# A change to a kernel

A Trainium2 kernel in Tile. Each change is traced through the code before it is run; then its result is given, and at the end why.

## The inputs

From the reference program:

~~~python
D_MODEL = 1024
BATCH = 1
SEQ = 1024
DEPTH = 2
DEC_BATCH = 8
DEC_SEQ = 8
PAST_LEN = 1024
PAGE_SIZE = 128
N_META = 16
N_EVEN = (DEPTH + 1) // 2
N_ODD = DEPTH // 2
D_SSM = D_MODEL // 2
SSM_GROUP = 16
N_SSM_GROUPS = D_SSM // SSM_GROUP
SSM_STATE = 64
HEAD_DIM = 64
N_Q_HEADS = (D_MODEL // 2) // HEAD_DIM
N_KV_HEADS = 2
GQ = N_Q_HEADS // N_KV_HEADS
D_Q = N_Q_HEADS * HEAD_DIM
D_KV = N_KV_HEADS * HEAD_DIM
D_IN_MIX = D_SSM + D_Q + 2 * D_KV
D_OUT_MIX = D_SSM + D_Q
WINDOW = 128
BLOCK = 128
N_BUCKETS = 32
MAX_DISTANCE = 128
CONV_DIM = D_MODEL
CONV_WIDTH = 31
D_FF = 2816
FFN_CONV_WIDTH = 3
EPS = 1e-6
NEG_INF = -1e30
kernel_name = 'hybrid_s5_swa_conformer_decode_step'
_first_inputs = setup_inputs
_narrow_inputs = setup_inputs
~~~

The reference program's inputs, by name, type and shape:

~~~text
x_prompt: float32 [1, 1024, 1024]
x_sample: float32 [8, 8, 1024]
state_ssm_re: float32 [1, 8, 32, 64]
state_ssm_im: float32 [1, 8, 32, 64]
cache_swa_k: float32 [1, 8, 128, 2, 64]
cache_swa_v: float32 [1, 8, 128, 2, 64]
state_conv: float32 [1, 8, 30, 1024]
state_ffn: float32 [2, 8, 2, 2816]
meta_tokens: float32 [16, 1024]
g_mix: float32 [2, 1024]
g_ffn: float32 [2, 1024]
g_final: float32 [1024]
w_in_mix: float32 [1, 1024, 1280]
ssm_lambda_re: float32 [1, 32, 64]
ssm_lambda_im: float32 [1, 32, 64]
ssm_log_step: float32 [1, 32]
ssm_b_re: float32 [1, 32, 64, 16]
ssm_b_im: float32 [1, 32, 64, 16]
ssm_c_re: float32 [1, 32, 16, 64]
ssm_c_im: float32 [1, 32, 16, 64]
ssm_d: float32 [1, 512]
ssm_w_glu: float32 [1, 512, 512]
ssm_b_glu: float32 [1, 512]
rel_bias: float32 [32, 8]
attn_sinks: float32 [1, 8]
w_out_mix: float32 [1, 1024, 1024]
conv_w_pw1: float32 [1, 1024, 2048]
conv_w_dw: float32 [1, 31, 1024]
conv_b_dw: float32 [1, 1024]
conv_ln_g: float32 [1, 1024]
conv_ln_b: float32 [1, 1024]
conv_w_pw2: float32 [1, 1024, 1024]
ffn_w_up: float32 [2, 1024, 5632]
ffn_w_conv: float32 [2, 3, 2816]
ffn_b_conv: float32 [2, 2816]
ffn_w_down: float32 [2, 2816, 1024]
~~~

## The kernel

This version passes the check below. Parts that the changes do not touch are left out, as marked.

~~~python
import math
from contextlib import ExitStack
import numpy as np
import concourse.bass as bass
import concourse.tile as tile
from concourse import mybir
from concourse._compat import with_exitstack
from concourse.masks import make_identity
F32 = mybir.dt.float32
F32R = mybir.dt.float32r
AF = mybir.ActivationFunctionType
OP = mybir.AluOpType
# ... lines 13 to 15 left out
P = 128
D = 1024
KT = D // P
# ... lines 19 to 30 left out
NK = 138
NKP = 130
GROUPS = (6, 6, 5, 5)
NRAW = 4
NSPL = 5
# ... lines 36 to 44 stand in the diff
        self.n = n
        self.c = n // 2
        self.np = np_
        self.col0 = col0
        self.toks = [0, 128, 256, 384, n - 128]
class Weights:
    def __init__(self, nk, dma):
        self.nk = nk
        self.dma = dma
        n = -(-nk // 4)
        size = -(-nk // n)
        self.cuts = [(i * size, min(size, nk - i * size)) for i in range(n)]
# ... lines 57 to 62 left out
class Pair:
    def __init__(self, a, b):
        self.units = [a, b]
class Unit:
    def __init__(self, w, act, s, epi):
        self.w = w
        self.act = act
        self.s = s
        self.epi = epi
def dap(t, off, dims):
    return bass.AP(tensor=t.tensor, offset=t.offset + off, ap=dims)
class Trunk:
    def __init__(self, ctx, tc, a, o, stop=None, dbg=None):
        self.ctx, self.tc, self.nc = ctx, tc, tc.nc
        self.a, self.o = a, o
        self.A = Stream("A", 528, 528, 0)
# ... lines 79 to 84 stand in the diff
        tc, ctx = self.tc, self.ctx
        mk = lambda name, bufs=1, **k: ctx.enter_context(
            tc.tile_pool(name=name, bufs=bufs, reuse_waits="tile", **k))
        self.dram = ctx.enter_context(tc.tile_pool(name="dram", bufs=1, space=DRAM))
        self.psu = ctx.enter_context(tc.tile_pool(name="psu", bufs=3, space=PSUM))
        self.psb = ctx.enter_context(tc.tile_pool(name="psb", bufs=2, space=PSUM))
# ... lines 91 to 94 left out
        self.wraw = mk("wraw", NRAW)
# ... lines 96 to 98 left out
        f = lambda name, shape: self.dram.tile(shape, F32, name=name, tag=name)
        self.uD = f("uD", [512, 8 * NK])
        self.mD = f("mD", [P, 32 * P])
# ... lines 102 to 104 left out
        self.yD = f("yD", [512, 8 * NK])
# ... lines 106 to 108 left out
        self.bD = f("bD", [8, P, 384])
    def right(self, name, bufs=1):
        return self.tc.alloc_tile_pool(name=name, bufs=bufs, side="right", reuse_waits="tile")
    def t_tile(self, cols=600, name="tt"):
        while self.later and self.nt - min(x[1] for x in self.later) > NT - 3:
            self.tick()
        self.nt += 1
        return self.tr.tile([P, 600], F32, tag="t", name=name)[:, :cols]
    def small(self, shape, name="sm"):
        return self.tiny.tile(shape, F32, tag="s", name=name, padded_shape=[P, 16])
    def bank(self, name="bk"):
        return self.psb.tile([P, 512], F32, tag="b", name=name)
    def xtile(self, s, k):
        return (self.xA if s is self.A else self.xB)[:, k, :]
    def actpair(self, kind, k, n, rows=P):
        hi = self.act.tile([P, 576], F32R, tag=f"{kind}{k}h", name=f"{kind}{k}h")
        lo = self.act.tile([P, 576], F32R, tag=f"{kind}{k}l", name=f"{kind}{k}l")
        return hi[:, :n], lo[:, :n]
    def chain(self, *stages, mark=None):
        mark = self.nt if mark is None else mark
# ... lines 129 to 153 left out
    def wblock(self, w2d, r0, nk, c0):
        def dma(raw, k0, n):
            r = r0 + k0 * P
            self.nc.sync.dma_start(raw[:, :n, :], w2d[r:r + n * P, c0:c0 + P].rearrange("(k p) m -> p k m", p=P))
        return Weights(nk, dma)
# ... lines 159 to 166 left out
    def wblock_oattn(self, m):
        w = self.a["w_out_mix"][0]
        def dma(raw, k0, n):
            for h in range(2):
                r0 = 512 + h * 256
                self.nc.sync.dma_start(raw[h * HD:(h + 1) * HD, :4, :],
                                       w[r0:r0 + 256, m * P:(m + 1) * P].rearrange("(k p) m -> p k m", p=HD))
        return Weights(4, dma)
# ... lines 175 to 187 left out
            raw = self.wraw.tile([P, 4, P], F32, tag="raw", name="raw")
# ... lines 189 to 212 left out
    def mm(self, units):
# ... lines 214 to 222 left out
        nk = units[0].w.nk
# ... lines 224 to 241 left out
    def pump(self):
        self.tick()
        for ent in list(self.bg):
            ent[2] += 0.5 * ent[1]
            while ent[2] >= 1:
                ent[2] -= 1
                try:
                    next(ent[0])
                except StopIteration:
                    self.bg.remove(ent)
                    break
    def add_bg(self, gen, rate=1.0):
        self.bg.append([gen, rate, 0.0])
# ... lines 255 to 272 left out
        ps = self.psu.tile([P, 2, 512], F32, tag="u", name="psum_s")
# ... lines 274 to 280 left out
        ps = self.psu.tile([P, 2, 512], F32, tag="u", name="psum_r")
# ... lines 282 to 299 left out
    def sq_acc(self, s, m, st):
        nc = self.nc
        if m == 0:
            st["acc"] = self.tr.tile([P, 576], F32, tag=f"acc{s.name}", name="acc", bufs=1)[:, :s.n]
# ... lines 304 to 308 left out
    def norm(self, s, gcol, kind, st, wait=4):
        for _ in range(wait):
# ... lines 311 to 313 left out
        for _ in range(5):
# ... lines 315 to 320 left out
    def start_norm(self, s, gname, g0, kind, st):
        st["h"] = []
        self.add_bg(self.norm(s, self.pc[gname] + g0, kind, st), 2)
    def epi_res(self, s, m, st=None):
        def epi(ps):
            nc = self.nc
            x = self.xtile(s, m)
            nc.vector.tensor_tensor(x.rearrange("p (a b) -> p a b", a=2), ps[:, :, :s.c],
                                    x.rearrange("p (a b) -> p a b", a=2), op=OP.add)
            if st is not None:
                self.chain(lambda: None, lambda: self.sq_acc(s, m, st))
        return epi
    def constants(self):
# ... lines 334 to 337 left out
        self.pt = c.tile([P, 512], F32, name="pt", tag="pt")
# ... lines 339 to 346 left out
    def load_x(self, s):
        nc, a = self.nc, self.a
        xp, xs, meta = a["x_prompt"][0], a["x_sample"].rearrange("b t d -> (b t) d"), a["meta_tokens"]
        kind = "a" if s is self.A else "y"
# ... lines 351 to 366 left out
    def take_x(self, s, wait):
# ... lines 368 to 373 left out
        rows = self.xrow
        ssq = self.const.tile([P, 2, 5], F32, name="ssq" + s.name, tag="ssq" + s.name)
        for t, off in enumerate(s.toks):
            lo = 512 if t == 4 else off
            hi = min(off + P, s.n)
            for hf in range(2):
                v = rows[2 * t + hf]
                junk = self.t_tile(512, "junk")
                nc.scalar.activation(junk, v, AF.Square, accum_out=ssq[:, hf, t:t + 1])
                ps = self.bank("xps") if s is self.B else self.psu.tile([P, 2, 512], F32, tag="u", name="xps")[:, hf]
# ... lines 384 to 392 left out
        for _ in range(wait):
# ... lines 394 to 397 left out
        out = self.h0A if s is self.A else self.h0B
        for k in range(KT):
            self.make_h(s, R, self.pc["g_mix"], "a" if s is self.A else "y", k, out)
            yield
    def load_params(self):
        nc, a = self.nc, self.a
        rows = [("g_mix", 16), ("g_ffn", 16), ("g_final", 8), ("ssm_b_glu", 4), ("ssm_d", 4),
                ("ffn_b_conv", 44), ("conv_b_dw", 8), ("conv_ln_g", 8), ("conv_ln_b", 8),
                ("ffn_w_conv", 132), ("conv_w_dw", 248)]
        self.pc = {}
# ... lines 408 to 410 left out
        for name, n in rows:
            self.pc[name] = r
            done = 0
            while done < n:
                take = min(n - done, P - r % P)
                nc.gpsimd.dma_start(self.pst[r % P:r % P + take, r // P, :],
                                    dap(a[name], done * P, [[P, take], [1, P]]))
# ... lines 418 to 433 stand in the diff
        if s is self.A:
            return self.xa.tile([P, KT, 552], F32, name="xA", tag="xA")
        return self.xb.tile([P, KT, 576], F32, name="xB", tag="xB")
    def spill(self, s):
        t, d = (self.xA, self.xaD) if s is self.A else (self.xB, self.xbD)
        self.nc.sync.dma_start(d.rearrange("p (k n) -> p k n", k=KT), t)
    def reload(self, s):
        t = self.area(s)[:, :, :s.n]
        d = self.xaD if s is self.A else self.xbD
        for h in range(2):
            self.nc.sync.dma_start(t[:, 4 * h:4 * h + 4], d.rearrange("p (k n) -> p k n", k=KT)[:, 4 * h:4 * h + 4])
        if s is self.A:
            self.xA = t
        else:
            self.xB = t
# ... lines 449 to 475 left out
    def prep_loads(self):
        nc, a, pp = self.nc, self.a, self.prep
        self.bt = pp.tile([P, 2, 16, 16], F32, name="bt", tag="bt")
        self.prow = pp.tile([P, 2, 4, 9, 16], F32, name="rows", tag="ee").rearrange("p a b c d -> p (a b c d)")[:16]
        rows = self.prow[:, :3 * P + 2]
# ... lines 481 to 497 left out
    def s5_prep1(self):
# ... lines 499 to 501 left out
        rows = self.prow
        V.tensor_copy(rows[:, 2 * P:3 * P].rearrange("p (g q) -> p g q", g=2),
                      rows[:, 3 * P:3 * P + 2].unsqueeze(2).to_broadcast([16, 2, 64]))
        ps = self.bank("psp")
# ... lines 506 to 510 left out
        lr, li, ls, dt, th, t1, t2, nn, dec, cs, sn, cre, cim, ar, ai, den = (pl[:, i, :] for i in range(16))
# ... lines 512 to 541 left out
        V.tensor_tensor(t1, ar, lr, op=OP.mult)
        V.tensor_tensor(t2, ai, li, op=OP.mult)
        V.tensor_tensor(t1, t1, t2, op=OP.add)
        V.tensor_tensor(cre, t1, den, op=OP.mult)
        yield
        V.tensor_tensor(t1, ai, lr, op=OP.mult)
        V.tensor_tensor(t2, ar, li, op=OP.mult)
        V.tensor_tensor(t1, t1, t2, op=OP.subtract)
        V.tensor_tensor(cim, t1, den, op=OP.mult)
        yield
    def s5_rot(self):
# ... lines 553 to 578 left out
        for _ in range(3):
# ... lines 580 to 598 left out
        for j in range(4):
            g4 = slice(4 * j, 4 * j + 4)
            tt = pp.tile([P, 2, 4, 9, 16], F32, name="tj", tag="tj")
            t1 = tz[:, 0:576].rearrange("p (g q b) -> p g q b", g=4, q=9)
# ... lines 603 to 611 left out
    def s5_prep(self):
# ... lines 613 to 658 left out
        ps = self.bank("psh")
# ... lines 660 to 664 left out
        for j in range(4):
# ... lines 666 to 683 left out
            y1 = self.t_tile(512, "y1").rearrange("p (g s c) -> p g s c", g=4, s=8)
            y2 = self.t_tile(512, "y2").rearrange("p (g s c) -> p g s c", g=4, s=8)
# ... lines 686 to 699 left out
            z = self.t_tile(240, "kz")
            V.memset(z[:, 0:112], 0.0)
            nc.scalar.copy(z[:, 112:240], ps[:, 0:P])
            dcol = self.pc["ssm_d"] + j
            V.scalar_tensor_tensor(z[:, 112:128], mask16, self.pt[:, dcol:dcol + 1], z[:, 112:128],
                                   op0=OP.mult, op1=OP.add)
            for s in range(8):
                nc.sync.dma_start(dap(self.mD, s * 16 * 4096 + 8 * j * P, [[P, 8], [4096, 16], [1, P]]),
                                  z[:, 112 - 16 * s:240 - 16 * s])
            yield
            for ri in range(2):
# ... lines 711 to 714 left out
                xf = self.t_tile(512, "xf")
                nc.scalar.copy(xf, ps)
                nc.sync.dma_start(dap(self.xfD, ri * 16 * P + 4 * j * P, [[32 * P, P], [1, 512]]), xf)
                yield
    def s5_main(self, gA):
# ... lines 720 to 750 stand in the diff
            for ri, ps in ((0, pr), (1, pi)):
                for gl in range(2):
                    for g2 in range(2):
                        nc.tensor.matmul(ps[g2 * 64:(g2 + 1) * 64, gl * NK:(gl + 1) * NK],
                                         xf[:, ri, gl, g2 * 64:(g2 + 1) * 64], u[:, 2 * gl + g2, :],
                                         start=True, stop=True)
            vr = pr[:, :2 * NK].rearrange("p (g k) -> p g k", g=2)
            vi = pi[:, :2 * NK].rearrange("p (g k) -> p g k", g=2)
            co, si = T[:, 0, :, 1:NKP + 1], T[:, 1, :, 1:NKP + 1]
            t1 = self.t_tile(2 * NKP, "t1").rearrange("p (g k) -> p g k", g=2)
            t2 = self.t_tile(2 * NKP, "t2").rearrange("p (g k) -> p g k", g=2)
            V.tensor_tensor(X[:, 0], vr[:, :, :NKP], co, op=OP.mult)
            V.tensor_tensor(t2, vr[:, :, :NKP], si, op=OP.mult)
            V.tensor_tensor(X[:, 1], vi[:, :, :NKP], co, op=OP.mult)
            V.tensor_tensor(t1, vi[:, :, :NKP], si, op=OP.mult)
            nc.scalar.copy(self.xs[:, 0, 2 * i:2 * i + 2, :], vr[:, :, NKP:NK])
            nc.scalar.copy(self.xs[:, 1, 2 * i:2 * i + 2, :], vi[:, :, NKP:NK])
            V.tensor_tensor(X[:, 1], X[:, 1], t2, op=OP.subtract)
            V.tensor_tensor(X[:, 0], X[:, 0], t1, op=OP.add)
        def stage2(i):
            T, X, H = t_(i), x_(i), h_(i)
            g0 = 2 * i
            for ri in range(2):
                for gl in range(2):
                    V.tensor_tensor_scan(X[:, ri, gl], self.r8[:, g0 + gl:g0 + gl + 1].to_broadcast([P, NKP]),
                                         X[:, ri, gl], 0.0, op0=OP.mult, op1=OP.add)
            t1 = self.t_tile(2 * NKP, "d1").rearrange("p (g k) -> p g k", g=2)
            t2 = self.t_tile(2 * NKP, "d2").rearrange("p (g k) -> p g k", g=2)
            co, si = T[:, 0, :, 1:NKP + 1], T[:, 1, :, 1:NKP + 1]
            hr, hi = H[:, 0, :, 1:NKP + 1], H[:, 1, :, 1:NKP + 1]
            V.memset(H[:, :, :, 0:1], 0.0)
            V.tensor_tensor(hr, co, X[:, 0], op=OP.mult)
            V.tensor_tensor(t2, si, X[:, 0], op=OP.mult)
            V.tensor_tensor(hi, co, X[:, 1], op=OP.mult)
            V.tensor_tensor(t1, si, X[:, 1], op=OP.mult)
            V.tensor_tensor(hi, hi, t2, op=OP.add)
            V.tensor_tensor(hr, hr, t1, op=OP.subtract)
            V.tensor_copy(self.hf[:, :, g0:g0 + 2], H[:, :, :, NKP])
            for ri in range(2):
                V.tensor_copy(H[:, ri, :, NKP:NK], self.h0[:, ri, :, g0:g0 + 2].rearrange("p b g -> p g b"))
        def stage3(i, g2, ys):
            u, m1, E, H = u_(i), m_(i), e_(i), h_(i)
# ... lines 793 to 810 left out
        for _ in range(4):
# ... lines 812 to 815 left out
        for i in range(10):
# ... lines 817 to 820 left out
            if i < 8:
                stage1(i)
                load(i + 2, xf_, self.xfD, P)
                yield
            if i >= 2:
                ys = self.t_tile(4 * NK, "ys").rearrange("p (g k) -> p g k", g=4)
# ... lines 827 to 829 left out
            if i >= 2:
                load_u(i + 2)
                load_m(i)
                load(i, e_, self.eD, P)
# ... lines 834 to 837 left out
            if i in (4, 6, 8):
                while self.nq < 4:
                    yield
                yr = self.s5_read(self.A, i // 2 - 2, "a", 0)
            if i in (5, 7, 9):
                self.s5_gelu(self.A, yr, i // 2 - 2, "a", 0, gA)
                yield
        yr = self.s5_read(self.A, 3, "a", 0)
        hs = self.t_tile(256, "hs").rearrange("p (r b g) -> p r b g", r=2, b=8)
        w = self.t_tile(256, "hw").rearrange("p (r b g) -> p r b g", r=2, b=8)
# ... lines 848 to 854 left out
        for _ in range(3):
            yield
        self.s5_gelu(self.A, yr, 3, "a", 0, gA)
        yield
        ps = self.bank("sps")
# ... lines 860 to 862 left out
        so = self.t_tile(512, "so")
        nc.scalar.copy(so[:, :256], ps[:, :256])
        nc.scalar.copy(so[:16, 256:512], ps[:16, 256:512])
# ... lines 866 to 872 stand in the diff
        y = y.rearrange("p (t k) -> p t k", t=8)
        self.nc.sync.dma_start(y, dap(self.yD, j * P * 8 * NK + s.col0 // 8, [[8 * NK, P], [NK, 8], [1, kk]]))
        return y
    def s5_gelu(self, s, y, j, kind, k0, out):
        nc = self.nc
        gt = self.t_tile(s.n, "gt")
        nc.scalar.activation(gt.rearrange("p (k t) -> p k t", t=8), y.rearrange("p t k -> p k t"),
                             AF.Gelu_apprx_tanh)
        hi, lo = self.actpair(kind, k0 + j, s.n)
# ... lines 882 to 906 stand in the diff
                             start=True, stop=True)
# ... lines 908 to 920 stand in the diff
            t = self.t_tile(s.n, "qst")
            self.nc.scalar.copy(t.rearrange("p (a b) -> p a b", a=2), ps[:, :, :s.c])
            self.nc.sync.dma_start(self.qD[j, :, s.col0:s.col0 + s.n], t)
# ... lines 924 to 928 left out
    def epi_v(self, s):
        def epi(ps):
            t = self.t_tile(s.n, "vst")
            self.chain(lambda: self.nc.scalar.copy(t.rearrange("p (a b) -> p a b", a=2), ps[:, :, :s.c]),
                       lambda: None, lambda: self.v_rows(s, t))
# ... lines 934 to 940 stand in the diff
            nc.tensor.transpose(ps[:, b * P:(b + 1) * P], vt[:, off + b * P:off + (b + 1) * P], self.ident)
        vtok = ap.tile([P, 4, P], F32, name="v" + s.name, tag="v" + s.name)
        nc.scalar.copy(vtok.rearrange("p a b -> p (a b)"), ps)
        if s is self.A:
# ... lines 945 to 953 left out
    def softmax_rows(self, pt, nq, nh, nk, sink, nsink):
        nc = self.nc
        V = nc.vector
        mx = self.small([P, 4], "mx")[:nq, :nh]
        V.tensor_reduce(mx, pt, axis=AX.X, op=OP.max)
        nm = self.small([P, 4], "nm")[:nq, :nh]
        V.scalar_tensor_tensor(nm, mx, -1.0, nsink[:nq], op0=OP.mult, op1=OP.min)
        es = self.small([P, 4], "es")[:nq, :nh]
        V.tensor_tensor(es, sink[:nq], nm, op=OP.add)
        sm = self.small([P, 4], "smx")[:nq, :nh]
        for h in range(nh):
            nc.scalar.activation(pt[:, h, :], pt[:, h, :], AF.Exp, bias=nm[:, h:h + 1], accum_out=sm[:, h:h + 1])
        nc.scalar.activation(es, es, AF.Exp)
        return sm, es
    def softmax_fin(self, pt, nh, sm, es):
        V = self.nc.vector
        V.tensor_tensor(sm, sm, es, op=OP.add)
        V.reciprocal(sm, sm)
        for h in range(nh):
# ... lines 973 to 986 stand in the diff
        for _ in range(4):
            yield
        n = len(todo)
        for i in range(n + 2):
            if i >= 2:
                (c0, nq, kc0, nk, bcol, vsegs, oc), kv = todo[i - 2]
                d = live[i - 2]
                d["PT"] = []
                for k, (vt, ko, m) in enumerate(vsegs):
                    ps = self.bank("tps")
# ... lines 997 to 1003 stand in the diff
            if 0 <= i - 1 < n:
                d = live[i - 1]
                self.softmax_fin(d["P"], 4, *d["s"])
                yield
            if i < n:
# ... lines 1009 to 1015 stand in the diff
                    for hh in range(2):
                        nc.tensor.matmul(v[:, hh, :], q[hs, 2 * pr + hh, :], self.kT[hs, kc0:kc0 + nk],
                                         start=True, stop=True)
                    h0 = 4 * kv + 2 * pr
                    V.scalar_tensor_tensor(pt[:, 2 * pr:2 * pr + 2, :], v, HD ** -0.5,
                                           self.bias[:nq, h0:h0 + 2, bcol:bcol + nk], op0=OP.mult, op1=OP.add)
                    if pr == 0:
                        yield
                sl = slice(4 * kv, 4 * kv + 4)
                sm, es = self.softmax_rows(pt, nq, 4, nk, self.sink[:, sl], self.nsink[:, sl])
                live[i] = {"P": pt, "s": (sm, es)}
                if kv == 0:
                    load_q(i // 2 + 1)
                yield
            if i >= 2:
                (c0, nq, kc0, nk, bcol, vsegs, oc), kv = todo[i - 2]
                hs = slice(64 * kv, 64 * kv + 64)
                d = live.pop(i - 2)
                ps = self.bank("ops")
                v = ps.rearrange("p (h k) -> p h k", h=4)[hs, :, :nq]
                for k, (vt, ko, m) in enumerate(vsegs):
                    nc.tensor.matmul(v, vt[:m, hs], d["PT"][k], start=(k == 0), stop=(k == len(vsegs) - 1))
# ... lines 1038 to 1045 stand in the diff
        for b in range(1, 4):
            c0 = 16 + b * P
            tasks.append((c0, P, c0 - P, 256, 0, [(vA[:, b - 1], 0, P), (vA[:, b], P, P)], c0))
        yield from self.attn_blocks(tasks, at)
        yield from self.split_at(self.A, st, "a", 4)
    def split_at(self, s, st, kind, k0):
        for j in range(4):
            hi, lo = self.actpair(kind, k0 + j, s.n)
            self.split(st["at"][:, j, :s.n], hi, lo, then=lambda p=(hi, lo): st["atp"].append(p))
            yield
# ... lines 1056 to 1061 stand in the diff
        vA, vB, vt = self.vA, self.vB, self.vsT
        nc.sync.dma_start(dap(self.o["swa_v_p"], 0, [[P, P], [1, P]]), vB[:, 3])
        tasks = []
# ... lines 1065 to 1068 left out
        yield from self.attn_blocks(tasks, at)
        ps = self.bank("kps")
# ... lines 1071 to 1073 left out
        so = self.t_tile(384, "so")
        nc.scalar.copy(so[:, :P], ps[:, :P])
        nc.scalar.copy(so[:64, P:384], ps[:64, P:384])
        nc.sync.dma_start(dap(self.o["swa_k_p"], 0, [[P, P], [1, P]]), so[:, :P])
        for nm, cch, c0 in (("swa_k_s", "cache_swa_k", P), ("swa_v_s", "cache_swa_v", 2 * P)):
# ... lines 1079 to 1085 stand in the diff
            kc = SB[:, 2 * grp, :512].rearrange("p (b d) -> p b d", b=4)
            vc = SB[:, 2 * grp + 1, :512].rearrange("p (b d) -> p b d", b=4)
            nc.sync.dma_start(kc, dap(a["cache_swa_k"], grp * 4 * P * P, [[P, P], [P * P, 4], [1, P]]))
            nc.sync.dma_start(vc, dap(a["cache_swa_v"], grp * 4 * P * P, [[P, P], [P * P, 4], [1, P]]))
# ... lines 1090 to 1097 left out
        for grp in range(2):
            kc = kcs[grp]
            kt = SB[:, 4 + grp, :544].rearrange("p (b k) -> p b k", b=4)
            vn = SB[:8, 6 + grp, :512].rearrange("p (b d) -> p b d", b=4)
# ... lines 1102 to 1113 left out
            kts.append(kt)
            vns.append(vn)
            yield
# ... lines 1117 to 1123 stand in the diff
                ps = self.bank("sps")
                for b in range(4):
                    bb = 4 * grp + b
                    nc.tensor.matmul(ps[32 * b:32 * b + 32, :136], qs[hs, bb, :], kt[hs, b, :],
                                     start=True, stop=True)
                nc.vector.scalar_tensor_tensor(pt[:, kv, :], ps[:, :136], HD ** -0.5, self.bias_s[:, kv, :],
                                               op0=OP.mult, op1=OP.add)
            sums.append(self.softmax_rows(pt, P, 2, 136, self.sink_s, self.nsink_s))
            pts.append(pt)
# ... lines 1133 to 1136 left out
        for grp in range(2):
            pt = pts[grp]
            ps = self.bank("tps")
# ... lines 1140 to 1146 stand in the diff
            yield
        for grp in range(2):
            t, vc, vn = trs[grp], vcs[grp], vns[grp]
            ps = self.bank("ops")
            for kv in range(2):
                hs = slice(64 * kv, 64 * kv + 64)
                for b in range(4):
                    out = ps[hs, 32 * b:32 * b + 32]
                    nc.tensor.matmul(out, vc[:, b, hs], t[:, kv, 32 * b:32 * b + 32], start=True, stop=False)
                    nc.tensor.matmul(out, vn[:, b, hs], t[:8, 2 + kv, 32 * b:32 * b + 32], start=False, stop=True)
            nc.scalar.copy(at[:, :, 512 + 32 * grp:544 + 32 * grp].rearrange("p j (b t) -> p j b t", b=4),
                           ps[:, :P].rearrange("p (b j t) -> p j b t", b=4, j=4))
            yield
    def epi_u(self, s, j):
        def epi(ps):
# ... lines 1162 to 1164 left out
            us = self.t_tile(s.n, "us").rearrange("p (s k) -> p s k", s=8)
            dst = us.rearrange("p s (a k) -> p a k s", a=2)
# ... lines 1167 to 1169 left out
            nc.sync.dma_start(dap(self.uD, j * P * 8 * NK + s.col0 // 8, [[8 * NK, P], [NK, 8], [1, kk]]), us)
        return epi
    def epi_glu(self, s, m, g, kind, k0, out):
        def epi(ps):
            nc = self.nc
            th = self.t_tile(s.n, "th")
            nc.scalar.activation(th.rearrange("p (a b) -> p a b", a=2), ps[:, :, :s.c], AF.Tanh,
                                 bias=self.hbglu[:, m:m + 1], scale=0.5)
            t = self.t_tile(s.n, "ya")
            hi, lo = g[m]
            nc.vector.tensor_tensor(t, hi.bitcast(F32), lo.bitcast(F32), op=OP.add)
            nc.vector.scalar_tensor_tensor(t, th, 1.0, t, op0=OP.add, op1=OP.mult)
            ohi, olo = self.actpair(kind, k0 + m, s.n)
            self.split(t, ohi, olo, scale=0.5, then=lambda: out.append((ohi, olo)))
        return epi
    def ffn(self, layer, s, h, st):
# ... lines 1186 to 1253 left out
    def load_fstate(self, layer):
        nc, a = self.nc, self.a
        st = self.fst
# ... lines 1257 to 1260 left out
        for _ in range(8):
            yield
        ps = self.bank("fps")
# ... lines 1264 to 1270 left out
        for _ in range(3):
            yield
        ps = self.bank("fps")
# ... lines 1274 to 1283 left out
    def pw1(self, s, h, st):
        w = self.a["conv_w_pw1"][0]
        items = []
# ... lines 1287 to 1316 left out
    def conv_prepare(self, s):
# ... lines 1318 to 1330 left out
        for _ in range(8):
            yield
        for b in range(DB):
            st = sts[b // 4][:120, (b % 4) * 256:(b % 4 + 1) * 256]
# ... lines 1335 to 1345 left out
        for _ in range(8):
# ... lines 1347 to 1363 left out
    def conv_bg(self, s, st, per=1):
# ... lines 1365 to 1367 left out
        area = self.area(s)
# ... lines 1369 to 1393 left out
        for _ in range(3):
# ... lines 1395 to 1412 left out
        for _ in range(4):
# ... lines 1414 to 1416 left out
        for _ in range(5):
# ... lines 1418 to 1444 left out
    def final_out(self, s, st, fast=False):
        nc = self.nc
        gc = self.pc["g_final"]
        self.flush()
        r = self.tok_sums(s, st["acc"])
        for k in range(KT):
            x = self.xtile(s, k)
            nc.vector.tensor_scalar(x, x, self.pt[:, gc + k:gc + k + 1], None, op0=OP.mult)
            if not fast and k % 4 == 3:
                yield
        for t, off in enumerate(s.toks):
            ot = self.cpool.tile([P, D], F32, tag="ot", name="ot", bufs=2)
# ... lines 1457 to 1467 left out
            if s is self.A:
                r0, dst = {0: (16, yp[0:112]), 4: (112, yp[496:512])}.get(t, (0, yp[off - 16:off + 112]))
            else:
                r0, dst = (64, ysm) if t == 4 else (0, yp[512 + off:640 + off])
            nc.sync.dma_start(dst, ot[r0:r0 + dst.shape[0]])
            if not fast:
                yield
    def build(self):
        nc, a, tc = self.nc, self.a, self.tc
        A, B = self.A, self.B
        self.pools()
        self.ctx.enter_context(tc.manual_schedule())
        items = []
        add = items.append
        bg = lambda g, r: (lambda: self.add_bg(g(), r))
        self.h0A, self.h0B = [], []
        win = a["w_in_mix"][0]
        w2 = a["conv_w_pw2"][0]
        wg = a["ssm_w_glu"][0]
        wo = a["w_out_mix"][0]
# ... lines 1488 to 1505 stand in the diff
            self.attn = tc.alloc_tile_pool(name="attn", bufs=1, reuse_waits="tile")
            self.kT = self.attn.tile([P, 1104], F32, name="kT", tag="kT")
# ... lines 1508 to 1511 left out
            self.load_to(NRAW)
            self.prep_loads2()
# ... lines 1514 to 1529 stand in the diff
            ks = [Unit(self.wblock(win, 0, KT, 1024), h, s, self.epi_k(s)),
                  Unit(self.wblock(win, 0, KT, 1152), h, s, self.epi_v(s))]
# ... lines 1532 to 1539 stand in the diff
                    yield
                yr = self.s5_read(B, j, "y", 4)
                for _ in range(4):
                    yield
                self.s5_gelu(B, yr, j, "y", 4, gB)
# ... lines 1545 to 1571 stand in the diff
        ups, tail = self.ffn(0, A, (lambda: nstA["h"]), pA)
        items += ups
        add(self.drain_bg)
        items += tail[:2]
        def after_attn():
            for _ in self.split_at(B, atB, "a", 0):
                self.tick()
            self.reload(B)
            self.attn2.release()
            self.attn.release()
            self.cpool = self.right("cpool")
# ... lines 1583 to 1585 left out
            self.add_bg(self.load_fstate(0), 1)
        add(after_attn)
        items += tail[2:]
        obs = [Unit(self.wblock_oattn(m), (lambda: atB["atp"]), B, self.epi_res(B, m, pB)) for m in range(KT)]
        add(lambda: self.start_norm(A, "g_mix", KT, "y", pA))
        items += obs
        cA, cB = {}, {}
        def start_conv(s, st, rate):
            self.spill(s)
            st["zp"] = []
            self.add_bg(self.conv_bg(s, st), rate)
        add(lambda: [None for _ in self.conv_prepare(A)])
        pw = self.pw1(A, (lambda: pA["h"]), cA)
        add(lambda: self.start_norm(B, "g_ffn", 0, "a", pB))
        items += pw[:2] + [lambda: start_conv(A, cA, RA)] + pw[2:]
        qA, qB = {}, {}
        ups, tail = self.ffn(0, B, (lambda: pB["h"]), qB)
        items += ups
        items += [lambda: cA.update(go=1)] + tail[:2] + [lambda: self.add_bg(self.store_fstate(0), 1)] + tail[2:]
        p2 = [Unit(self.wblock(w2, 0, KT, m * P), (lambda: cA["zp"]), A, self.epi_res(A, m, qA)) for m in range(KT)]
        add(lambda: self.start_norm(B, "g_mix", KT, "y", qB))
        add(lambda: self.add_bg(self.conv_prepare(B), 1))
        items += p2
        pw = self.pw1(B, (lambda: qB["h"]), cB)
        add(lambda: self.start_norm(A, "g_ffn", KT, "a", qA))
        items += pw[:2] + [lambda: start_conv(B, cB, RB)] + pw[2:]
        add(lambda: self.add_bg(self.store_cstate(), 1))
        rA, rB = {}, {}
        ups, tail = self.ffn(1, A, (lambda: qA["h"]), rA)
        items += ups
        items += [lambda: cB.update(go=1)] + tail[:4]
# ... lines 1617 to 1629 left out
        for _ in self.final_out(B, zB, fast=True):
# ... lines 1631 to 1665 left out
    for name, shape in _OUTS:
# ... lines 1667 to 1671 left out
~~~

## The check

Each version is built for the chip and then run in the instruction-level simulator with its race detector on. The run must end, and the outputs must be finite and agree with the reference within bounds. A version can fail by a data race, a semaphore race, a deadlock, NaN or inf, wrong values, a read of memory that it has not written, or a refusal by the build. The simulator fills memory that was never written with NaN and refuses most reads of bytes that still belong to an earlier tile. Tile gives a tile its slot at its first write; tiles of one tag take their slots in the order in which the code first writes them, while other ready work may be reordered; a deadlock over slots is found when the kernel is built.

## Change 1, to the kernel above

~~~diff
--- before.py
+++ after.py
@@ -36,9 +36,9 @@
 NT = 5
 NB = 2
 R5 = 1.0
-RT = 1.5
+RT = 1.0
 RA = 1.0
-RB = 1.0
+RB = 0.9
 class Stream:
     def __init__(self, name, n, np_, col0):
         self.name = name
@@ -79,6 +79,7 @@
         self.B = Stream("B", 576, 512, 528)
         self.bg = []
         self.later = []
+        self.nbuf = {}
         self.now = self.nt = 0
         self.dbg = dbg or {}
     def pools(self):
@@ -418,16 +419,15 @@
                 done += take
                 r += take
         self.npar = r
-    def take_params(self, t0, t1):
-        nc = self.nc
-        r, pc = self.npar, self.pc
+    def take_params(self, rows=None):
+        nc = self.nc
+        r, pc = rows or self.npar, self.pc
         ps = self.bank("pps")
-        for t in range(t0, t1):
+        for t in range(-(-r // P)):
             n = min(P, r - t * P)
             nc.tensor.transpose(ps[:, t * P:t * P + n], self.pst[:n, t, :], self.ident[:n, :n])
-        r = min(r, t1 * P)
-        nc.vector.tensor_copy(self.pt[:, t0 * P:r], ps[:, t0 * P:r])
-        if t0 == 0:
+        nc.vector.tensor_copy(self.pt[:, :r], ps[:, :r])
+        if not rows:
             for t, n, w in ((self.hbglu, "ssm_b_glu", 4), (self.hlng, "conv_ln_g", 8), (self.hlnb, "conv_ln_b", 8)):
                 nc.vector.tensor_scalar(t, self.pt[:, pc[n]:pc[n] + w], 0.5, None, op0=OP.mult)
     def area(self, s):
@@ -720,31 +720,28 @@
         nc = self.nc
         V = nc.vector
         sp = self.s5p
-        SA = self.area(self.A)
-        SB = self.area(self.B)
+        wp = self.s5w
         self.xs = sp.tile([P, 2, 16, 8], F32, name="xs", tag="xs")
         self.hf = sp.tile([P, 2, 16], F32, name="hf", tag="hfin")
-        us = lambda i: SA[:, 7, :4 * NK] if i % 4 == 3 else SB[:, i % 4, :4 * NK]
-        u_ = lambda i: us(i).rearrange("p (g k) -> p g k", g=4)
-        xf_ = lambda i: SB[:, 3 + i % 2, :512].rearrange("p (r g q) -> p r g q", r=2, g=2)
-        t_ = lambda i: SB[:, 5 + i % 2, :528].rearrange("p (r g n) -> p r g n", r=2, g=2)
-        e_ = lambda i: (SB[:, 7] if i % 2 else SA[:, 0])[:, :512].rearrange("p (r g q) -> p r g q", r=2, g=2)
-        m_ = lambda i: SA[:, 1 + i % 2, :512].rearrange("p (g q) -> p g q", g=4)
-        x_ = lambda i: SA[:, 3 + i % 2, :4 * NKP].rearrange("p (r g k) -> p r g k", r=2, g=2)
-        h_ = lambda i: SA[:, 5 + i % 2, :4 * NK].rearrange("p (r g k) -> p r g k", r=2, g=2)
+        def slot(tag, shape, n):
+            ts = [wp.tile([P] + shape, F32, name=tag, tag=f"{tag}{q}") for q in range(n)]
+            return lambda i: ts[i % n]
+        u_, m_ = slot("u", [4, NK], 4), slot("m", [4, P], 2)
+        xf_, t_, e_ = slot("xf", [2, 2, P], 2), slot("T", [2, 2, 132], 2), slot("e", [2, 2, P], 2)
+        x_, h_ = slot("X", [2, 2, NKP], 2), slot("H", [2, 2, NK], 2)
         half = lambda d, i, n: dap(d, 2 * i * n, [[32 * n, P], [16 * n, 2], [1, 2 * n]])
         flat3 = lambda v: v.rearrange("p r g n -> p r (g n)")
         def load_u(i):
             if i < 8:
                 for g in range(4):
-                    nc.sync.dma_start(us(i)[:, g * NK:(g + 1) * NK],
+                    nc.sync.dma_start(u_(i)[:, g, :],
                                       dap(self.uD, (4 * i + g) * 16 * 8 * NK, [[NK, 8], [8 * NK, 16], [1, NK]]))
         def load(i, v, d, n):
             if i < 8:
                 nc.sync.dma_start(flat3(v(i)), half(d, i, n))
         def load_m(i):
             if i < 8:
-                nc.sync.dma_start(SA[:, 1 + i % 2, :512], dap(self.mD, 4 * i * P, [[4096, P], [1, 512]]))
+                nc.sync.dma_start(m_(i).rearrange("p g q -> p (g q)"), dap(self.mD, 4 * i * P, [[4096, P], [1, 512]]))
         def stage1(i):
             u, xf, T, X = u_(i), xf_(i), t_(i), x_(i)
             pr, pi = self.bank("xr"), self.bank("xi")
@@ -866,7 +863,6 @@
         for ri, (ps_, pp_) in enumerate((("ssm_re_s", "ssm_re_p"), ("ssm_im_s", "ssm_im_p"))):
             nc.sync.dma_start(dap(self.o[ps_], 0, [[P, P], [1, P]]), so[:, ri * P:(ri + 1) * P])
             nc.sync.dma_start(dap(self.o[pp_], 0, [[P, 16], [1, P]]), so[:16, 256 + ri * P:256 + (ri + 1) * P])
-        self.s5done = 1
     def s5_read(self, s, j, kind, k0):
         kk = s.n // 8
         y = self.act.tile([P, 576], F32, tag=f"{kind}{k0 + j}h", name="yrd")[:, :s.n]
@@ -882,25 +878,18 @@
         self.split(gt, hi, lo, then=lambda: out.append((hi, lo)))
     def attn_setup(self):
         nc, a = self.nc, self.a
-        ap = self.attn2
-        self.bias = ap.tile([P, 8, 256], F32, name="bias", tag="bias")
-        self.bias_s = ap.tile([P, 2, 136], F32, name="bias_s", tag="bias_s")
+        ap = self.attn
+        SA = self.area(self.A).rearrange("p a b -> p (a b)")
         self.sink = ap.tile([P, 8], F32, name="sink", tag="sink")
         self.nsink = ap.tile([P, 8], F32, name="nsink", tag="nsink")
-        self.sink_s = ap.tile([P, 2], F32, name="sink_s", tag="sink_s")
-        self.nsink_s = ap.tile([P, 2], F32, name="nsink_s", tag="nsink_s")
-        rel = self.t_tile(392, "rel")
+        rel = SA[:, 0:392]
         nc.vector.memset(rel[32:33, 0:8], NEG)
         nc.sync.dma_start(rel[0:32, 0:8], a["rel_bias"])
         nc.sync.dma_start(rel[0:33, 8:392], a["c_onehot"])
         nc.sync.dma_start(self.sink, dap(a["attn_sinks"], 0, [[0, P], [1, 8]]))
-        for b in range(4):
-            for kv in range(2):
-                nc.sync.dma_start(self.sink_s[32 * b:32 * b + 32, kv:kv + 1],
-                                  dap(a["attn_sinks"], 4 * kv, [[1, 4], [0, 8], [1, 1]]))
-        yield
+        for _ in range(4):
+            yield
         nc.vector.tensor_scalar(self.nsink, self.sink, -1.0, None, op0=OP.mult)
-        nc.vector.tensor_scalar(self.nsink_s, self.sink_s, -1.0, None, op0=OP.mult)
         for h in range(8):
             ps = self.bank("bps")
             nc.tensor.matmul(ps[:, :384], rel[0:33, h:h + 1].to_broadcast([33, P]), rel[0:33, 8:392],
@@ -908,13 +897,39 @@
             sb = self.t_tile(384, "bsb")
             nc.scalar.copy(sb, ps[:, :384])
             nc.sync.dma_start(self.bD[h], sb)
-            if h % 2:
-                yield
-        nc.sync.dma_start(self.bias, dap(self.bD, 127, [[383, P], [P * 384, 8], [1, 256]]))
+            yield
+        while len(self.h0B) < KT:
+            yield
+        SB = self.area(self.B).rearrange("p a b -> p (a b)")
+        self.load_bias(SB[:, 0:2048].rearrange("p (h k) -> p h k", h=8))
+        self.atA = SB[:, 2048:2048 + 4 * 528].rearrange("p (j n) -> p j n", j=4)
+        v4 = lambda c, k: SA[:, c:c + 4 * k].rearrange("p (h k) -> p h k", h=4)
+        self.abuf = {"P": [v4(0, 256), v4(1024, 256)], "PT": [v4(2048, P), v4(2560, P)],
+                     "q": [v4(3072, P), v4(3584, P)]}
+        for _ in range(4):
+            yield
+    def load_bias(self, t):
+        self.bias = t
+        self.nc.sync.dma_start(t, dap(self.bD, 127, [[383, P], [P * 384, 8], [1, 256]]))
+    def attn_setup_s(self):
+        nc, a = self.nc, self.a
+        ap = self.attn2
+        self.load_bias(ap.tile([P, 8, 256], F32, name="bias", tag="bias"))
+        self.bias_s = ap.tile([P, 2, 136], F32, name="bias_s", tag="bias_s")
+        self.sink_s = ap.tile([P, 2], F32, name="sink_s", tag="sink_s")
+        self.nsink_s = ap.tile([P, 2], F32, name="nsink_s", tag="nsink_s")
         for b in range(4):
             for kv in range(2):
-                nc.sync.dma_start(self.bias_s[32 * b:32 * b + 32, kv, :],
-                                  dap(self.bD, 4 * kv * P * 384 + 127, [[P * 384, 4], [383, 8], [1, 136]]))
+                nc.gpsimd.dma_start(self.sink_s[32 * b:32 * b + 32, kv:kv + 1],
+                                    dap(a["attn_sinks"], 4 * kv, [[1, 4], [0, 8], [1, 1]]))
+                nc.gpsimd.dma_start(self.bias_s[32 * b:32 * b + 32, kv, :],
+                                    dap(self.bD, 4 * kv * P * 384 + 127, [[P * 384, 4], [383, 8], [1, 136]]))
+        nc.gpsimd.tensor_scalar(self.nsink_s, self.sink_s, -1.0, None, op0=OP.mult)
+        self.abuf = {k: [ap.tile([P, 4, n], F32, name=k, tag=f"{k}{i}") for i in range(2)]
+                     for k, n in (("P", 256), ("PT", P), ("q", P))}
+    def buf(self, kind):
+        self.nbuf[kind] = self.nbuf.get(kind, 0) + 1
+        return self.abuf[kind][self.nbuf[kind] % 2]
     def epi_q(self, s, j):
         def epi(ps):
             self.nq += 1
@@ -934,7 +949,7 @@
         return epi
     def v_rows(self, s, vt):
         nc = self.nc
-        ap = self.attn if s is self.A else self.attn2
+        ap = self.attn
         off = 16 if s is self.A else 0
         ps = self.bank("vps")
         for b in range(4):
@@ -973,14 +988,13 @@
             V.tensor_scalar(pt[:, h, :], pt[:, h, :], sm[:, h:h + 1], None, op0=OP.mult)
     def attn_blocks(self, tasks, at):
         nc = self.nc
-        ap = self.attn2
         V = nc.vector
         todo = [(t, kv) for t in tasks for kv in range(2)]
         qs, live = {}, {}
         def load_q(i):
             if i < len(tasks):
                 c0, nq = tasks[i][:2]
-                q = ap.tile([P, 4, P], F32, name="qb", tag="qb", bufs=2)[:, :, :nq]
+                q = self.buf("q")[:, :, :nq]
                 nc.sync.dma_start(q, dap(self.qD, c0, [[1104, P], [P * 1104, 4], [1, nq]]))
                 qs[i] = q
         load_q(0)
@@ -997,7 +1011,7 @@
                     v = ps.rearrange("p (h k) -> p h k", h=4)[:m, :, :nq]
                     for h in range(4):
                         nc.tensor.transpose(v[:, h, :], d["P"][:, h, ko:ko + m], self.ident[:nq, :nq])
-                    t = ap.tile([P, 4, P], F32, name="PT", tag="PT", bufs=2)[:m, :, :nq]
+                    t = self.buf("PT")[:m, :, :nq]
                     nc.scalar.copy(t, v)
                     d["PT"].append(t)
                     yield
@@ -1009,7 +1023,7 @@
                 (c0, nq, kc0, nk, bcol, vsegs, oc), kv = todo[i]
                 hs = slice(64 * kv, 64 * kv + 64)
                 q = qs[i // 2]
-                pt = ap.tile([P, 4, 256], F32, name="P", tag="P", bufs=2)[:nq, :, :nk]
+                pt = self.buf("P")[:nq, :, :nk]
                 for pr in range(2):
                     ps = self.bank("sps")
                     v = ps.rearrange("p (h k) -> p h k", h=2)[:nq, :, :nk]
@@ -1038,8 +1052,7 @@
                 nc.scalar.copy(at[hs, :, oc:oc + nq], v)
                 yield
     def attn_A(self, st):
-        at = self.attn2.tile([P, 4, 576], F32, name="at", tag="at")
-        st["at"] = at
+        at = st["at"] = self.atA
         vm, vA = self.vm, self.vA
         tasks = [(0, 16, 0, 16, 128, [(vm, 0, 16)], 0),
                  (16, P, 0, 144, 112, [(vm, 0, 16), (vA[:, 0], 16, P)], 16)]
@@ -1056,6 +1069,7 @@
     def attn_B(self, st):
         nc, a = self.nc, self.a
         ap = self.attn2
+        self.attn_setup_s()
         SB = self.area(self.B)
         at = self.attn2.tile([P, 4, 576], F32, name="at", tag="at")
         st["at"] = at
@@ -1079,7 +1093,7 @@
             nc.sync.dma_start(dap(self.o[nm], 120 * P, [[P * P, 8], [P, 8], [1, P]]), so[:64, c0:c0 + P])
             nc.sync.dma_start(dap(self.o[nm], 0, [[P * P, 8], [1, 120 * P]]),
                               dap(a[cch], 8 * P, [[P * P, 8], [1, 120 * P]]))
-        q = ap.tile([P, 4, P], F32, name="qb", tag="qb", bufs=2)[:, :, :64]
+        q = self.buf("q")[:, :, :64]
         nc.sync.dma_start(q, dap(self.qD, 1040, [[1104, P], [P * 1104, 4], [1, 64]]))
         kcs, vcs = [], []
         for grp in range(2):
@@ -1117,7 +1131,7 @@
         pts, sums, trs = [], [], []
         for grp in range(2):
             kt = kts[grp]
-            pt = ap.tile([P, 4, 256], F32, name="P", tag="P", bufs=2).rearrange("p a b -> p (a b)")[:, :272]
+            pt = self.buf("P").rearrange("p a b -> p (a b)")[:, :272]
             pt = pt.rearrange("p (v k) -> p v k", v=2)
             for kv in range(2):
                 hs = slice(64 * kv, 64 * kv + 64)
@@ -1140,7 +1154,7 @@
             for kv in range(2):
                 nc.tensor.transpose(ps[:, kv * P:(kv + 1) * P], pt[:, kv, 0:P], self.ident)
                 nc.tensor.transpose(ps[:8, 256 + kv * P:256 + (kv + 1) * P], pt[:, kv, P:136], self.ident)
-            t = ap.tile([P, 4, P], F32, name="PT", tag="PT", bufs=2)
+            t = self.buf("PT")
             nc.scalar.copy(t[:, 0:2].rearrange("p a b -> p (a b)"), ps[:, :256])
             nc.scalar.copy(t[:8, 2:4].rearrange("p a b -> p (a b)"), ps[:8, 256:512])
             trs.append(t)
@@ -1488,18 +1502,22 @@
         atA, atB = {"atp": []}, {"atp": []}
         gA, gB, yaA, yaB = [], [], [], []
         self.nu = self.nq = self.s5done = 0
-        def mixers():
+        def s5():
             yield from self.s5_prep()
             while self.nu < 8:
                 yield
             self.prep.release()
-            self.attn2 = tc.alloc_tile_pool(name="attn2", bufs=1, reuse_waits="tile")
-            self.add_bg(self.s5_main(gA), R5)
+            self.s5w = self.right("s5w")
+            yield from self.s5_main(gA)
+            self.s5w.release()
+            self.s5p.release()
+            self.s5done = 1
+            yield
+        def attn():
             yield from self.attn_setup()
             while self.nq < 4:
                 yield
-            self.add_bg(self.attn_A(atA), RT)
-            yield
+            yield from self.attn_A(atA)
         def start():
             self.s5p = self.right("s5p")
             self.prep = self.right("prep")
@@ -1514,16 +1532,17 @@
             p1 = self.s5_prep1()
             for i, _ in enumerate(self.take_x(A, 1)):
                 if i == 4:
-                    self.take_params(0, 1)
+                    self.take_params(16)
                 next(p1, None)
                 self.tick()
-            self.take_params(1, 4)
+            self.take_params()
             for _ in p1:
                 pass
             self.s5_rot()
             self.load_x(B)
             self.add_bg(self.take_x(B, 4), 2)
-            self.add_bg(mixers(), 1.5)
+            self.add_bg(attn(), RT)
+            self.add_bg(s5(), R5)
         add(start)
         def in_units(s, h):
             us = [Unit(self.wblock(win, 0, KT, j * P), h, s, self.epi_u(s, j)) for j in range(4)]
@@ -1532,8 +1551,7 @@
             return us, ks + [Unit(self.wblock_q(j), h, s, self.epi_q(s, j)) for j in range(4)]
         uA, kA = in_units(A, lambda: self.h0A)
         uB, kB = in_units(B, lambda: self.h0B)
-        items += [Pair(uA[0], uA[1])] + uA[2:] + kA[:2] + uB + kA[2:]
-        items += kB
+        items += [Pair(kA[0], kA[1])] + kA[2:] + uA + uB + kB
         def gelu_b():
             for j in range(4):
                 while self.ydone <= j:
@@ -1545,27 +1563,25 @@
                 yield
         add(bg(gelu_b, 1))
         nstA, nstB = {}, {}
-        for m in range(4):
-            add(Unit(self.wblock(wg, 0, 4, m * P), gA, A, self.epi_glu(A, m, gA, "y", 0, yaA)))
-        def free_s5():
+        gluA = [Unit(self.wblock(wg, 0, 4, m * P), gA, A, self.epi_glu(A, m, gA, "y", 0, yaA)) for m in range(4)]
+        gluB = [Unit(self.wblock(wg, 0, 4, m * P), gB, B, self.epi_glu(B, m, gB, "y", 0, yaB)) for m in range(4)]
+        yaAu = [Unit(self.wblock(wo, 0, 4, m * P), yaA, A, self.epi_res(A, m, nstA)) for m in range(KT)]
+        yaBu = [Unit(self.wblock(wo, 0, 4, m * P), yaB, B, self.epi_res(B, m)) for m in range(KT)]
+        oA = [Unit(self.wblock_oattn(m), (lambda: atA["atp"]), A, self.epi_res(A, m)) for m in range(KT)]
+        def back():
+            while len(atA["atp"]) < 4:
+                self.pump()
+            self.reload(A)
+            self.reload(B)
+        add(back)
+        items += oA + gluA + gluB + yaAu
+        add(lambda: self.start_norm(A, "g_ffn", 0, "a", nstA))
+        items += yaBu
+        def start_attn_b():
             while not self.s5done:
                 self.pump()
-            self.s5p.release()
-            self.reload(A)
-            self.reload(B)
-        add(free_s5)
-        for m in range(KT):
-            add(Unit(self.wblock(wo, 0, 4, m * P), yaA, A, self.epi_res(A, m)))
-        for m in range(4):
-            add(Unit(self.wblock(wg, 0, 4, m * P), gB, B, self.epi_glu(B, m, gB, "y", 0, yaB)))
-        yaBu = [Unit(self.wblock(wo, 0, 4, m * P), yaB, B, self.epi_res(B, m)) for m in range(KT)]
-        items += yaBu[:NB]
-        for m in range(KT):
-            add(Unit(self.wblock_oattn(m), (lambda: atA["atp"]), A, self.epi_res(A, m, nstA)))
-        add(lambda: self.start_norm(A, "g_ffn", 0, "a", nstA))
-        items += yaBu[NB:]
-        def start_attn_b():
             self.spill(B)
+            self.attn2 = tc.alloc_tile_pool(name="attn2", bufs=1, reuse_waits="tile")
             self.add_bg(self.attn_B(atB), 0.7)
         add(start_attn_b)
         pA, pB = {}, {}
~~~

### Trace

1. Hunks in order.
- `RT` 1.0, `RB` 0.9, new `self.nbuf`: pacing and a counter.
- `take_params(rows)`: first call `take_params(16)`, then the full call; touches `pst`, `pt`, bank "pps".
- `s5_main`: buffers move from areas `SA`/`SB` to tiles of a new pool `s5w`; `s5done` moves to `s5()`.
- `attn_setup`: `rel` and `abuf` become views of a new `area(A)`; `bias` and `atA` become views of a new `area(B)`.
- `attn_setup_s`: `bias`, `bias_s`, `sink_s`, `nsink_s` and `abuf` in `attn2`, with gpsimd DMAs and one gpsimd `tensor_scalar`.
- `buf()` replaces the `bufs=2` tags; `v_rows` always uses `attn`.
- `build`: `s5()` and `attn()` replace `mixers`; k, q units of A now come first; `back` reloads A and B; order `oA, gluA, gluB, yaAu`; `attn2` is allocated later.

2. `take_params(16)`: one trip, n=16, `ps[:, 0:16]` copied to `pt[:, :16]`, which is `g_mix` (16 rows). The full call has r = 16+16+8+4+4+44+8+8+8+132+248 = 496, four trips, last n=112, within 512 columns. It rewrites `pt[:, :16]` with equal values, and Tile orders that write against readers of `pt`. The `hbglu` writes run on the second call, long before `gluA`. Are `g_ffn` or `ssm_d` read between the calls? `ssm_d` is read in `s5_prep`, added as background after `self.take_params()`.

3. `s5w` slots. `u_`: `i % 4` over four tags. `load_u(i + 2)` at i=2 fills u[0] with block 4, after stage3 of block 0 (the `ys` section of trip 2). At i=5 it fills u[3] with block 7; i=6 is skipped by `i < 8`. The old `us(3)` went to `SA[:, 7]`, so four slots existed before too. `load(i + 2, xf_)` follows `stage1(i)` on the same parity. Shapes: u 552, xf 512, T 528, X 520, H 552 columns, equal to the old views. Size: 8832+4096+4096+4224+4096+4160+4416 = 33,920 B per partition.

4. Space. At that point the old code held `attn2`: bias 8192, bias_s 1088, at 9216, vB 2048, vsT 256, qs 1024, qb 4096, PT 4096, P 8192 = 38,208 B plus sinks. The new code holds `s5w` 33,920 plus vB 2048, vsT 256, `sink` and `nsink` in `attn`. `start_attn_b` allocates `attn2` only after `s5done`, which is set after both releases. `attn` is larger by vB, vsT, `sink` and `nsink`, which `attn2` lacks, so that sum is level. The right side releases `s5w` and then `s5p`, in stack order. No growth shows once `prep` is released.

5. Is `xA` overwritten by `rel = SA[:, 0:392]` before it is consumed? `area(A)` makes a new tile of tag `xA`, and `attn()` is added after the `take_x(A, 1)` loop, whose `make_h` calls are then issued. The new tile's first write follows the old tile's release. `back` calls `reload(A)`, which reads `xaD`. The spill lines lie in the left-out part of `take_x` (384 to 397), so their place cannot be traced for A.

6. The same question for B. The old `area(B)` came after `self.nu >= 8`. The new one comes after `while len(self.h0B) < KT: yield`. `h0B` is filled by the last loop of `take_x`, `self.make_h(..., k, out)` for k=0..7, so everything before that loop has been issued once the eighth entry exists. Only a `yield` follows `make_h` in that loop and nothing follows the loop, so the printed wait covers the readers of `xB`.

7. Layout. SA has 8×552 = 4416 columns: P at 0 and 1024, PT at 2048 and 2560, q at 3072 and 3584, end 4096. SB has 4608: bias 0..2048, atA 2048..4160. The regions are disjoint and inside. `rel` overlaps P[0], but all eight bias matmuls are issued before `abuf` exists, and both are the same tile, so the WAR edge is tracked.

8. `buf` rotation, with no slot allocator to guard it.
- q: `load_q(0)` takes index 1; i=0 loads q1 into index 0; i=2 loads q2 into index 1, after the matmuls of i=0 and i=1 that read q0. At i=8, `load_q(5)` is skipped with 5 tasks.
- P: trip i takes index (i+1)%2, the same as trip i-2. The transposes of `d["P"]` for i-2 are at the top of trip i, before the new scores are written.
- PT: at most two `vsegs` per trip in the printed tasks, alternating, both consumed by the "ops" matmuls of the same trip.
- Sample part: two P and two PT, one per `grp`, on different indices. The q for column 1040 is loaded after `attn_blocks` ends.
Each overwrite follows its last reader in program order.

9. Inputs of `attn_A`. Unit order is k, v, q0..q3 of A, so `nq` reaches 4 with A's queries alone, after `epi_k`. `epi_q` increments and stores to `qD` in one call. `vA`/`vm` come from a three-stage chain started at the first Pair, and `attn_setup` has at least 4+8+4 yields before `attn_A` reads them. `atA` coverage: columns 0..16, 16..144, 144, 272 and 400..528, on both partition halves, so `split_at` reads `[:528]` fully written.

10. Tags "a4".."a7". `split_at(A, st, "a", 4)` allocates `a4h..a7l`, which `h0A` also uses. Does it take them before uA has read `h0A`? `attn_A` starts after `h0B` is complete and has 4 + about 60 yields at 0.5 per pump, against four uA units directly after the q units. uA is issued first by a wide margin, though pumps per unit are in the left-out `mm`. `s5_read(A, j, "a", 0)` needs `nu >= 8`, after uA and uB.

11. Tags "y". `gB` uses y4..y7, `yaA` uses y0..y3, `h0B` used all eight. `gelu_b` is added after `kB`. New order: gluA writes y0-3, then gluB's `epi_glu(..., "y", 0, yaB)` allocates y0-3 again, and `yaAu` comes only afterwards: `items += oA + gluA + gluB + yaAu`. The old code ran all eight `yaA` units before gluB.

12. Following that. `actpair("y", 0+m)` gives tag `y{m}h`/`y{m}l` for both. The second tile of `y0h` needs a slot while the first still has readers: all eight `yaAu` units, each contracting over four k tiles. With one slot, the write of `yaB[0]` waits on `yaAu` matmuls. Those sit behind gluB's matmuls on PE, under `manual_schedule`. gluB[0]'s epilogue: ACT tanh, DVE add and multiply, then `split` into `ohi, olo`, which blocks. The ACT or DVE stream holding that write also carries the later gluB epilogues and `epi_res` of `yaAu` (DVE). `psu` has `bufs=3`, so at most three unevacuated units proceed. `yaAu[7]` needs its PSUM slot freed by earlier epilogues queued behind the blocked write, while the release of `y0h` needs `yaAu[7]`. That is a cycle.

13. Does `act` have two slots per tag? Its `mk` line is left out; `mk` defaults to `bufs=1`. 32 tags × 2304 B = 73,728 B; doubled it is 147,456 B, and with the areas (17,664 + 18,432), `tr` (12,000 + two accumulators of 2304), `wraw` (8192) and `s5w` (33,920) it passes 208 KiB. So one slot per tag.

14. Remaining. The gpsimd `tensor_scalar` works on SBUF operands only, written by DMAs that Tile orders. `back` waits for four `atp` entries before new area tiles are made. `nstA` accumulates on `yaAu`, now A's last residual add.

15. Weighing. Steps 2 to 10 close or rest on pacing with margin. Steps 11 to 13 give a fault on every schedule: `yaB` claims the single slots of y0-3 before the `yaAu` units that read `yaA` can finish. The forecast is a deadlock over slots, found at build.

Verdict before the run: it deadlocks (chance of passing: 10 in 100).

### Result

The version deadlocked.

~~~text
DeadlockException: Deadlock detected!
Tile raw_4071 (needed by I-4072, InstDMACopy from kernel.py::158) is waiting for a slot of tag 'raw' (without tag= or offset=, a tile's tag is its name) of pool 'wraw' (bufs=4); all of that tag's slots are held by raw_3911, raw_3951, raw_3991, raw_4031.
Tile y0h_4039 (needed by I-4041, InstActivation from kernel.py::146) is waiting for a slot of tag 'y0h' (without tag= or offset=, a tile's tag is its name) of pool 'act' (bufs=1); all of that tag's slots are held by y0h_3879.
Tile pu_4162 (needed by I-4163, InstMatmult from kernel.py::234) is waiting for a slot of tag 'u' of pool 'psu' (bufs=3); all of that tag's slots are held by pu_4042, pu_4082, pu_4122.
If the tiles on a line above must be live at the same time, raise bufs= for their tag or give some of them another tag.
  line 1684, in kernel: with tile.TileContext(nc) as tc:
~~~

## Trying a fix

Steps 11 and 12 found it: y0h_4039 is the tile of gluB[0], four glu units after y0h_3879 of gluA[0], whose yaAu readers come later. pu_4162 and raw_4071 wait behind that block. A repair must issue yaAu before gluB in `items += oA + gluA + gluB + yaAu`.

~~~diff
--- before.py
+++ after.py
@@ -1575,5 +1575,5 @@
             self.reload(B)
         add(back)
-        items += oA + gluA + gluB + yaAu
+        items += oA + gluA + yaAu + gluB
         add(lambda: self.start_norm(A, "g_ffn", 0, "a", nstA))
         items += yaBu
~~~

All eight readers of yaA now precede the first write of yaB, so each y0 to y3 slot is freed by work already issued; no tile or byte is added. gluB reads y4 to y7 and yaBu still follows it, while the norm of A writes a0 to a7 after their readers. Risks are the left-out waits in `mm` for freshly split operands, and a race or wrong value in the moved buffers that the deadlock hid. Chance of passing: 77 in 100.

The patched version passed the check.

The run confirms that moving `gluB` behind `yaAu` cures the deadlock for the check, and shows no second fault; the patched version was not run on a chip. It gives up the gate units between `gluA` and `yaAu`, and `start_norm` of A now follows `gluB`. "A repair must issue yaAu before gluB" goes too far: other tags or a second slot for the tiles of `yaB` would also break the cycle, if the space for them can be found.

## Why change 1 failed

The rule comes from the message and the code: where a tag of pool `act` has `bufs=1`, a second tile of that tag cannot be written until every reader of the first has finished. The same tags stood in the original kernel, protected by the loop that added the eight units that read `yaA` before the B gate units.

On a chip. The build stops while the instructions are being ordered, so no program exists and nothing reaches a chip.

The trace in hindsight. Steps 11 and 12 decided it, and they hold. Step 13 rested on the left-out `mk` line of `act` and a size argument (242,272 B if doubled, against about 208 KiB); the message confirms `bufs=1`. Step 12 left the blocked engine open, and the message names an activation. Steps 5 and 10 rested on left-out lines (the spill, the pumps per unit in `mm`). The patched version keeps the code of steps 2 to 9 and the order that step 10 relies on, and the check found no fault there. The trace named no second fault, and the run showed none.

To carry over. When a change reorders units whose epilogues allocate tiles under shared tags, list each tag's successive tiles and its slots, and check that every reader of a tile is issued before the unit that first writes the tile that needs its slot, or can still run while that write waits.
